# A change to a kernel

A Trainium2 kernel in raw Bass. Each change is traced through the code before it is run; then its result is given, and at the end why.

## The inputs

From the reference program:

~~~python
D_MODEL = 1024
BATCH = 1
SEQ = 256
DEPTH = 1
CTX_LEN = 256
GRID_W = 64
NORM_EPS = 1e-6
SGU_WIDTH = 1024
SGU_GROUPS = 8
SGU_GROUP_DIM = SGU_WIDTH // SGU_GROUPS
CHUNK = 128
TINY_DIM = 64
ATTN_BLOCK = 128
ROPE_BASE = 10000.0
NA_HEADS = 16
NA_HEAD_DIM = 32
NA_WIDTH = NA_HEADS * NA_HEAD_DIM
NA_ROWS = 8
NA_COLS = 16
N_EXPERTS = 64
TOP_K = 8
EXPERT_FF = 256
SHARED_FF = 256
ROUTE_SCALE = 2.5
EXPERT_BLOCK = 128
COL_U = 0
COL_V = COL_U + SGU_WIDTH
COL_TQ = COL_V + SGU_WIDTH
COL_TK = COL_TQ + TINY_DIM
COL_TV = COL_TK + TINY_DIM
COL_NQ = COL_TV + TINY_DIM
COL_NK = COL_NQ + NA_WIDTH
COL_NV = COL_NK + NA_WIDTH
COL_GA = COL_NV + NA_WIDTH
COL_GB = COL_GA + D_MODEL
IN_WIDTH = COL_GB + D_MODEL
DEPTH_2 = 2
HEAD_DIM = 64
SB_HEADS = 8
MOBA_HEADS = 8
SB_WIDTH = SB_HEADS * HEAD_DIM
MOBA_WIDTH = MOBA_HEADS * HEAD_DIM
SB_Q_BLOCK = 128
MOBA_BLOCK = 256
MOBA_TOPK = 3
MOBA_Q_CHUNK = 128
ROPE_THETA = 500000.0
ROPE_DIM = HEAD_DIM // 4
LN_EPS = 1e-5
def setup_inputs(seed=0):
    out = dict(first_inputs(seed))
    for name, value in second_inputs(seed + 1).items():
        if name != "x":
            out[name + "_2"] = value
    return out
def setup_inputs(seed=0):
    import zlib
    import numpy as np
    out = dict(_drawn_inputs(seed))
    spreads = {}
    factors = {'b_in': 4.1, 'sgu_ln_b': 8.0, 'na_rpb': 21.678}
    for name, (base, spread) in spreads.items():
        noise = np.random.default_rng([zlib.crc32(name.encode()), seed]).standard_normal(out[name].shape)
        drawn = base * np.exp(spread * noise) if base else spread * noise
        out[name] = __import__('jax').numpy.asarray(drawn.astype(out[name].dtype))
    for name, factor in factors.items():
        out[name] = (out[name] * factor).astype(out[name].dtype)
    return out
~~~

## The kernel

This version passes the check below. Parts that the changes do not touch are left out, as marked.

~~~python
from contextlib import ExitStack
import numpy as np
import concourse.bass as bass
from concourse import mybir
ALU = mybir.AluOpType
ACT = mybir.ActivationFunctionType
# ... lines 7 to 12 stand in the diff
TT = S // P
KT = D // P
CTX = 256
# ... lines 16 to 20 left out
TINY = 64
NH, NDH = 16, 32
NW = NH * NDH
NA_ROWS, NA_COLS = 8, 16
E = 64
# ... lines 26 to 31 stand in the diff
COL_GA = COL_NQ + 3 * NW
COL_GB = COL_GA + D
L2 = 2
# ... lines 35 to 38 left out
FT = DFF // P
ALPHA = (2 * L2) ** 0.25
CHUNK = 512
# ... lines 42 to 53 stand in the diff
def constants():
    c = np.zeros((P, N_CONST), np.float32)
    def put(name, value):
        at, n = CONST[name]
        c[:, at:at + n] = np.asarray(value, np.float32).reshape(P, n)
# ... lines 59 to 61 left out
    put("past01", k < q)
    put("future", np.where(k <= q, 0.0, MASKED))
    put("own_future", np.where(k < q, 0.0, MASKED))
# ... lines 65 to 70 stand in the diff
    inv = np.float32(10000.0) ** (-np.arange(quarter, dtype=np.float32) / np.float32(quarter))
    ang = (pos[:, :, None] * inv).astype(np.float32).reshape(TT, P, 2 * quarter).transpose(1, 0, 2)
    put("tcos", np.cos(ang))
# ... lines 74 to 79 left out
class Ring:
    def __init__(self, slots):
        self.slots = list(slots)
        self.at = 0
        self.count = {s: 0 for s in self.slots}
        self.place = {}
        self.owner = {s: None for s in self.slots}
        self.before = {}
        self.in_loop = None
    def take(self, key):
        s = self.slots[self.at % len(self.slots)]
        assert key not in self.place, key
        self.place[key] = (s, self.count[s], 0)
        self.before[key] = [self.owner[s]] if self.owner[s] is not None else []
        self.owner[s] = key
        self.count[s] += 1
        self.at += 1
        if self.in_loop is not None:
            self.in_loop[1].append(key)
    def loop(self):
        self.in_loop = (self.at, [], dict(self.count), dict(self.owner))
    def end_loop(self, iterations):
        at0, keys, start, owner0 = self.in_loop
        first = {}
        for key in keys:
            s, n, _ = self.place[key]
            self.place[key] = (s, n, self.count[s] - start[s])
            first.setdefault(s, key)
        for s, key in first.items():
            self.before[key] = self.before[key] + [("previous iteration", self.owner[s])]
        for s in self.slots:
            self.count[s] = start[s] + iterations * (self.count[s] - start[s])
        self.in_loop = None
# ... lines 113 to 118 left out
def plan():
    main, long, hold = Ring([0, 1, 2]), Ring([3, 4, 5, 6]), Ring([7])
    units = Ring(range(SLOTS))
    freed_by, sources, order = {}, {}, []
    def unit(key, job, *source):
        units.take(key)
        freed_by[key] = job
        sources[key] = source
        order.append(key)
    def chunk(key, job, *source):
        for half in range(2):
# ... lines 130 to 194 left out
    for n in range(2):
        chunk(("wo", n), ("wo", n, 1), "w_out", n * CHUNK)
        for t in range(TT):
            long.take(("wo", n, t))
    for g in range(4):
# ... lines 200 to 205 stand in the diff
    for f in range(2):
        main.take(("shg", f))
# ... lines 208 to 225 stand in the diff
        main.take(("l_xT", g))
    for name, at in (("qs", 0), ("ks", 1)):
# ... lines 228 to 282 left out
    banks = {**main.place, **long.place, **hold.place}
# ... lines 284 to 286 left out
LAYER_KEYS = ("l_in", "bs", "bm", "l_wo", "fg", "fu", "fd")
DVE_STEPS_PER_LAYER = 104
def build(nc, a):
    banks, units, freed_by, sources, order = plan()
    ctx = ExitStack()
    with ctx:
        def sb(name, *dims, dt=F32):
            return ctx.enter_context(nc.sbuf_tensor(name, [P, *dims], dt))
        sems = {}
        def sem(name):
            if name not in sems:
                sems[name] = ctx.enter_context(nc.semaphore(name))
            return sems[name]
        psum = [ctx.enter_context(nc.psum_tensor(f"bank{b}", [P, CHUNK], F32)) for b in range(8)]
        bank_full = [sem(f"bank_full{b}") for b in range(8)]
        bank_free = [sem(f"bank_free{b}") for b in range(8)]
        landed = [sem(f"weights_landed{s}") for s in range(SLOTS)]
# ... lines 304 to 311 stand in the diff
            return v
        class Columns:
            def __init__(self):
# ... lines 315 to 321 stand in the diff
        sc_col = cc.take(2 * KT)
        ada_b = cc.take(48)
# ... lines 324 to 326 left out
        in_b = cc.take(8)
        bs = cc.take(GROUPS)
# ... lines 329 to 338 stand in the diff
            if len(dims) == 3:
                return v.rearrange("p (a b c) -> p a b c", b=dims[1], c=dims[2])
            return v
# ... lines 342 to 360 left out
        h2, h2T = area(0, TT, D), area(2048, KT, S)
        y = area(4096, TT, D)
        act_ff = area(6144, 2, S)
# ... lines 364 to 371 stand in the diff
        qmT, kmT, vm = area(7168, 4, S), area(8192, 4, S), area(9216, TT, W2)
        gates = area(10240, 2, TT, D)
# ... lines 374 to 381 left out
        def bank(key):
            return psum[banks[key][0]]
        def wait_bank(eng, key, it=0):
            b, n, per = banks[key]
            if n or per:
                eng.wait_ge(bank_free[b], n + it * per)
        def wait_full(eng, key, it=0):
            b, n, per = banks[key]
            eng.wait_ge(bank_full[b], n + 1 + it * per)
        def wait_out(eng, key, it=0):
            b, n, per = banks[key]
            eng.wait_ge(bank_free[b], n + 1 + it * per)
        def full(ins, key):
# ... lines 395 to 400 stand in the diff
        def w(key, rows_, cols_):
            s = units.place[key][0]
            return ring[:, s, 0:rows_ * cols_].rearrange("p (k n) -> p k n", n=cols_)
# ... lines 404 to 406 left out
                pieces.append((col + n * CHUNK, CHUNK, (name, n, 1)))
        piece_of = {p[2][:-1]: i for i, p in enumerate(pieces)}
# ... lines 409 to 414 stand in the diff
                s = units.place[key][0]
                for before in units.before[key]:
                    back = before[0] == "previous iteration"
                    job = freed_by[before[1] if back else before]
                    at = (it - 1) if back else it
                    b, n, per = banks[job]
                    if back:
                        assert n + 1 > per, (key, job)
                    if per:
                        sp.wait_ge(bank_full[b], n + 1 + at * per)
                        sp.sem_inc(sem("slots_freed"), 1)
                    else:
                        sp.wait_ge(bank_full[b], n + 1)
                kind, *src = sources[key]
                if kind == "rows":
                    name, col, half = src
                    m = a[name][it] if name.endswith("_2") else a[name]
                    dst = w(key, 4, CHUNK)
                    view = m[half * CHUNK:(half + 1) * CHUNK, col:col + CHUNK]
                elif kind == "half":
                    name, col = src
                    m = a[name][it] if name.endswith("_2") else a[name]
                    dst, view = w(key, 4, CHUNK), m[:, col:col + CHUNK]
                elif kind == "tiny":
                    dst, view = w(key, KT, 3 * TINY), a["w_in"][:, COL_TQ:COL_NQ]
                elif kind == "ff":
                    name, col = src
                    m = a[name][it] if name.endswith("_2") else a[name]
                    dst, view = w(key, KT, FF), m[:, col:col + FF]
                elif kind == "down":
                    name, row = src
# ... lines 446 to 465 stand in the diff
                        load(key, layer)
            sp.wait_ge(sem("x_new"), TT + 2 * TT * L2)
            sp.dma_start(a["out"].rearrange("(t p) d -> p t d", p=P), x[:, :, :]).then_inc(sem("stored"), 16)
            sp.wait_ge(sem("stored"), 16)
        @block.gpsimd
        def _(pool):
# ... lines 472 to 487 left out
            for half in range(2):
                first = NA_ROWS - 1 - (TT - 1) * 2 - half
# ... lines 490 to 495 left out
            pool.dma_start(ln_g, bcast("sgu_ln_g", 0, D)).then_inc(sem("sgu_landed"), 16)
            pool.dma_start(ln_b, bcast("sgu_ln_b", 0, D)).then_inc(sem("sgu_landed"), 16)
# ... lines 498 to 502 left out
            nc.gpsimd.tensor_tensor(flat, flat, k("window").unsqueeze(1).to_broadcast([P, NH * DR, GRID_W]),
                                    ALU.add).then_inc(sem("posb_ready"), 1)
# ... lines 505 to 508 left out
            wait_out(pool, ("oaT", 3))
            wait_out(pool, ("obT", 1))
            pool.dma_start(fin_g, bcast("final_norm_g", 0, D)).then_inc(sem("fin_landed"), 16)
# ... lines 512 to 517 stand in the diff
                    row = a[name][layer]
                    pool.dma_start(ln[:, j, :], row.partition_broadcast(P)).then_inc(sem("ln_landed"), 16)
        def wait_weights_of_item(eng, i, it):
            if i < NI:
                eng.wait_ge(sem("stick_weights"), NI * it + i + 1)
            else:
                wait_out(eng, ("sc", i), it)
        @block.tensor
        def _(pe):
            mm = nc.tensor.matmul
            def turn(dst, src, m=P):
                return nc.tensor.transpose(dst, src, k("ident")[0:m, 0:m])
# ... lines 530 to 536 left out
            def token_major(key, left, t, units_, kts, it=0, cols_=CHUNK, done=True):
                wait_bank(pe, key, it)
                n = 0
                for uk in units_:
                    wait_weights(pe, uk, it)
                    wv = w(uk, kts, cols_)
# ... lines 543 to 547 left out
            def feature_major(key, right, tokens, units_, fts, it=0):
                wait_bank(pe, key, it)
                for s_, f in enumerate(fts):
                    for n in range(KT):
                        uk = units_[n // 4]
# ... lines 553 to 649 left out
            for t in range(TT):
                wait_out(pe, ("tO", t))
                pe.wait_ge(sem("v_normed"), t + 1)
                for n in range(2):
                    key = ("sg", t, n)
                    wait_bank(pe, key)
                    for g in range(4):
                        at = (4 * n + g) * P
# ... lines 658 to 687 left out
            pe.wait_ge(sem("h2_ready"), TT)
            for g in range(4):
                turn_tiles(("h2T", g), h2, g)
            for g in range(4):
                wait_out(pe, ("h2T", g))
# ... lines 693 to 699 left out
            def gate_up(key, right, gk, uk, f, f_in_unit, it=0):
                wait_bank(pe, key, it)
                for j, unit_key in enumerate((gk, uk)):
                    wait_weights(pe, unit_key, it)
                    for kt in range(KT):
# ... lines 705 to 727 stand in the diff
                    turn_tiles(("l_xT", g), x, g, layer)
                for g in range(4):
# ... lines 730 to 738 left out
                for i in range(2 * NI + 2):
# ... lines 740 to 762 left out
                    if i >= 2:
# ... lines 764 to 769 left out
                        for j in range(nh):
                            h, to = HEAD[h0 + j], (h0 + j) * DH2
                            for kt in range(kts):
                                at = (j * kts + kt) * P
# ... lines 774 to 828 left out
        def _(act):
# ... lines 830 to 858 left out
            for i in range(NA_STEPS + 1):
                if i < NA_STEPS:
# ... lines 861 to 863 left out
                    out(A(pr[:, i % 2, :], bank(("ns", i))[:, :], ACT.Exp, bias=cols_na[0][:, i:i + 1],
                          accum_out=cols_na[1][:, i:i + 1]), ("ns", i))
# ... lines 866 to 871 left out
            for which, (buf, name) in enumerate(((v_, "v"), (u_, "u"))):
                for t in range(TT):
                    for n in range(2):
                        wait_out(act, (name, n, t))
                    A(buf[:, t, :], buf[:, t, :], ACT.Gelu).then_inc(sem("gelu_done"), 1)
            act.wait_ge(sem("v_var"), 1)
            A(small[:, 20:22], small[:, 18:20], ACT.Sqrt).then_inc(sem("v_root"), 1)
            for buf, name in ((ga, "ga"), (gb, "gb")):
                for t in range(TT):
                    for n in range(2):
                        wait_out(act, (name, n, t))
                    A(buf[:, t, :], buf[:, t, :], ACT.Sigmoid).then_inc(sem("gates_done"), 1)
# ... lines 884 to 893 left out
            A(small[:, 26:28], small[:, 24:26], ACT.Sqrt).then_inc(sem("roots2"), 1)
            for g in range(4):
                wait_full(act, ("h2T", g))
                out(A(h2T[:, 2 * g:2 * g + 2, :].rearrange("p a b -> p (a b)"), bank(("h2T", g))[:, :], ACT.Copy), ("h2T", g))
            for t in range(TT):
                wait_full(act, ("rt", t))
                out(A(score[:, t, :], bank(("rt", t))[:, 0:E], ACT.Sigmoid), ("rt", t))
            def silus(job, it=0):
# ... lines 902 to 910 stand in the diff
                for g in range(4):
                    wait_full(act, ("l_xT", g), layer)
# ... lines 913 to 916 left out
                for i in range(2 * NI + 3):
# ... lines 918 to 934 left out
                    if i < NI:
                        wait_full(act, ("sc", i), layer)
                        A(es[:, i % 2, :], bank(("sc", i))[:, :], ACT.Abs).then_inc(sem("abs_ready"), 1)
                        act.wait_ge(sem("abs_ready"), NI * layer + i + 1)
                        A(es[:, i % 2, :], es[:, i % 2, :], ACT.Exp, scale=-1.0).then_inc(sem("exp_done"), 1)
                        act.wait_ge(sem("exp_done"), NI * layer + i + 1)
                        A(es[:, i % 2, :], es[:, i % 2, :], ACT.Ln, bias=1.0).then_inc(sem("ln_done"), 1)
# ... lines 942 to 974 left out
        def _(dve):
# ... lines 976 to 978 left out
            def step(ins, it=0):
                ins.then_inc(own, 1)
                count[0] += 1
                return ins
            def settle(it=None):
                dve.wait_ge(own, count[0] if it is None else count[0] + it * count[2])
# ... lines 985 to 1146 left out
                        out(V.tensor_copy(rows[:, v - 1, n * CHUNK:(n + 1) * CHUNK], bank(("row", v - 1, n))[:, :]), ("row", v - 1, n))
            for n in range(2):
                wait_full(dve, ("row", 3, n))
                out(V.tensor_copy(rows[:, 3, n * CHUNK:(n + 1) * CHUNK], bank(("row", 3, n))[:, :]), ("row", 3, n))
# ... lines 1151 to 1163 left out
            for n in range(2):
                for t in range(TT):
# ... lines 1166 to 1172 left out
                    V.tensor_tensor(mg[:, t, c], ga[:, t, c], gb[:, t, c], ALU.add).then_inc(sem("merged"), 1)
            for v in range(4):
                for n in range(2):
                    wait_out(dve, ("row", v, n))
# ... lines 1177 to 1194 left out
            for t in range(TT):
# ... lines 1196 to 1198 left out
                V.tensor_tensor(h2[:, t, :], h2[:, t, :], rows[:, 3, :], ALU.add).then_inc(sem("h2_ready"), 1)
            dve.wait_ge(sem("router_landed"), 32)
            for t in range(TT):
                wait_out(dve, ("rt", t))
                step(V.tensor_tensor(biased[:, t, :], score[:, t, :], rt_b, ALU.add))
# ... lines 1204 to 1225 stand in the diff
                    out(V.tensor_copy(y[:, t, n * CHUNK:(n + 1) * CHUNK], bank(("shd", n, t))[:, :]), ("shd", n, t))
# ... lines 1227 to 1246 stand in the diff
                step(V.tensor_tensor(x[:, t, :], x[:, t, :], y[:, t, :], ALU.add))
                settle()
# ... lines 1249 to 1259 left out
            for t in range(TT):
                V.scalar_tensor_tensor(out=x[:, t, :], in0=x[:, t, :], scalar=small[:, 34 + t:35 + t],
                                       in1=fin_g, op0=ALU.mult, op1=ALU.mult).then_inc(sem("x_new"), 1)
            dve.wait_ge(sem("x_new"), TT)
            before = count[0]
            count[2] = DVE_STEPS_PER_LAYER
            with dve.Fori(0, L2) as layer:
                def layer_norm(jobs, g, b, which):
# ... lines 1268 to 1276 left out
                    for t in range(TT):
# ... lines 1278 to 1280 left out
                        dve.sem_inc(sem("stats_read"), 1)
# ... lines 1282 to 1420 left out
def kernel(**inputs):
# ... lines 1422 to 1448 left out
    arrays, handles = {}, {}
    for name, value in data.items():
        value = np.ascontiguousarray(value)
        arrays["in_" + name] = value
# ... lines 1453 to 1458 stand in the diff
~~~

## The check

Each version is built for the chip and then run in the instruction-level simulator with its race detector on. The run must end, and the outputs must be finite and agree with the reference within bounds. A version can fail by a data race, a semaphore race, a deadlock, NaN or inf, wrong values, a read of memory that it has not written, or a refusal by the build. The simulator fills memory that was never written with NaN and refuses most reads of bytes that still belong to an earlier tile.

## Change 1, to the kernel above

~~~diff
--- before.py
+++ after.py
@@ -7,6 +7,7 @@
 AX_X = mybir.AxisListType.X
 F32 = mybir.dt.float32
 U32 = mybir.dt.uint32
+I32 = mybir.dt.int32
 P = 128
 D = 1024
 S = 256
@@ -26,6 +27,9 @@
 TOP_K = 8
 FF = 256
 ROUTE_SCALE = 2.5
+CAP = 80
+XB = 4
+ROUND = 3
 COL_U, COL_V, COL_TQ = 0, D, 2 * D
 COL_NQ = COL_TQ + 3 * TINY
 COL_NK, COL_NV = COL_NQ + NW, COL_NQ + 2 * NW
@@ -42,12 +46,13 @@
 MASKED = -1e30
 SLOTS = 9
 SLOT = 2048
+ARENA = 30464
 DR = 6
 CONST = {}
 _at = 0
 for _name, _n in [("ident", P), ("ones", P), ("past01", P), ("future", P), ("own_future", P),
                   ("window", GRID_W), ("zeros", S), ("tcos", TT * 32), ("tsin", TT * 32),
-                  ("pcos", TT * 8), ("psin", TT * 8)]:
+                  ("pcos", TT * 8), ("psin", TT * 8), ("earlier", P), ("slot", CAP), ("expert", E), ("token", TT)]:
     CONST[_name] = (_at, _n)
     _at += _n
 N_CONST = _at
@@ -65,6 +70,10 @@
     cq, ck = (np.arange(P) % GRID_W)[:, None], np.arange(GRID_W)[None, :]
     start = np.clip(cq - NA_COLS // 2, 0, GRID_W - NA_COLS)
     put("window", np.where((ck >= start) & (ck < start + NA_COLS), 0.0, MASKED))
+    put("earlier", q < k)
+    put("slot", np.broadcast_to(np.arange(1, CAP + 1), (P, CAP)))
+    put("expert", np.broadcast_to(np.arange(E), (P, E)))
+    put("token", np.arange(S).reshape(TT, P).T)
     tok = np.arange(S)
     quarter = TINY // 4
     pos = np.stack([tok // GRID_W, tok % GRID_W], -1).astype(np.float32)
@@ -200,6 +209,11 @@
         main.take(("h2T", g))
     for t in range(TT):
         main.take(("rt", t))
+    for t in range(TT):
+        main.take(("rk", t))
+    main.take(("cnt", 0))
+    for i in range(2):
+        hold.take(("ix", i))
     unit(("shg",), ("shg", 1), "ff", "w_sh_gate", 0)
     unit(("shu",), ("shg", 1), "ff", "w_sh_up", 0)
     unit(("shd",), ("shd", 1, 1), "down", "w_sh_down", 0)
@@ -208,18 +222,27 @@
     for n in range(2):
         for t in range(TT):
             long.take(("shd", n, t))
+    def expert_step(which, down_which, turn):
+        if which is not None:
+            unit(("eg", which), ("gu", which), "expert", "w_e_gate")
+            unit(("eu", which), ("gu", which), "expert", "w_e_up")
+            main.take(("gu", which))
+        if turn is not None:
+            for half in range(2):
+                main.take(("gT", turn, half))
+        if down_which is not None:
+            unit(("ed", down_which), ("yd", down_which, 1), "expert", "w_e_down")
+            for n in range(2):
+                long.take(("yd", down_which, n))
+    expert_step(None, None, "first")
+    expert_step("first", None, "second")
     for r in (main, long, units):
         r.loop()
-    unit(("eg",), ("eg", 1), "expert", "w_e_gate")
-    unit(("eu",), ("eg", 1), "expert", "w_e_up")
-    unit(("ed",), ("ed", 1, 1), "expert", "w_e_down")
-    for f in range(2):
-        main.take(("eg", f))
-    for n in range(2):
-        for t in range(TT):
-            long.take(("ed", n, t))
+    for j in range(ROUND):
+        expert_step(j, j, j)
     for r in (main, long, units):
-        r.end_loop(E)
+        r.end_loop((E - 1) // ROUND)
+    expert_step(None, "last", None)
     for r in (main, long, hold, units):
         r.loop()
     for g in range(4):
@@ -304,8 +327,13 @@
         ring = sb("weight_ring", SLOTS, SLOT)
         const = sb("const", N_CONST)
         x = sb("x", TT, D)
-        cols = sb("cols", 400)
-        arena = sb("arena", 30720)
+        cols = sb("cols", 440)
+        arena = sb("arena", ARENA)
+        token_of = sb("token_of", E + 1, dt=U32)
+        token_now = sb("token_now", ROUND, dt=U32)
+        row_of = sb("row_of", TT * TOP_K, dt=U32)
+        top_e = sb("top_e", TT * TOP_K, dt=U32)
+        counts = sb("counts", E + 1, dt=I32)
         def k(name, *dims):
             at, n = CONST[name]
             v = const[:, at:at + n]
@@ -315,7 +343,7 @@
                 self.at = 0
             def take(self, n):
                 self.at += n
-                assert self.at <= 400
+                assert self.at <= 440
                 return cols[:, self.at - n:self.at]
         cc = Columns()
         c_col = cc.take(2 * KT)
@@ -329,10 +357,11 @@
         small = cc.take(64)
         cols_na = cc.take(NA_STEPS), cc.take(NA_STEPS)
         mbn, mbs = cc.take(TT * H2), cc.take(TT * H2)
+        w_of, pos_of, row_f = (cc.take(TT * TOP_K) for _ in range(3))
         lnm, lnv = cc.take(2 * TT), cc.take(2 * TT)
         def area(at, *dims):
             n = int(np.prod(dims))
-            assert at + n <= 30720
+            assert at + n <= ARENA
             v = arena[:, at:at + n]
             if len(dims) == 2:
                 return v.rearrange("p (a b) -> p a b", b=dims[1])
@@ -364,8 +393,17 @@
         ffs = area(6656, 2, S)
         w_rt = area(7168, KT, E)
         rt_b = area(7680, E)
-        score, biased, rep, wt = (area(7744 + 128 * i, TT, E) for i in range(4))
+        score, biased, rep_, wt = (area(7744 + 128 * i, TT, E) for i in range(4))
         top = area(8256, TT, 8)
+        pos = area(8272, TT, E)
+        over = area(8400, TT, E)
+        xg = area(8704, ROUND, D)
+        xgT = area(11776, ROUND, KT * CAP)
+        sil = area(13696, ROUND, 2 * CAP)
+        hid = area(24576, ROUND, 2 * CAP)
+        ys = area(21504, ROUND, D)
+        onehot = area(19456, ROUND, TT * XB * CAP)
+        back = area(8704, 4, D)
         xT = area(0, KT, S)
         qsT, ksT, vs = area(2048, 4, S), area(3072, 4, S), area(4096, TT, W2)
         qk = area(5120, 2, TT, W2)
@@ -395,6 +433,11 @@
             ins.then_inc(bank_full[banks[key][0]], 1)
         def out(ins, key):
             ins.then_inc(bank_free[banks[key][0]], 1)
+        def wait_around(eng, first, key, it):
+            wait_out(eng, first)
+            b, n, per = banks[key]
+            assert n + 1 > per
+            eng.wait_ge(bank_free[b], n + 1 - per + it * per)
         def wait_weights(eng, key, it=0):
             s, n, per = units.place[key]
             eng.wait_ge(landed[s], 16 * (n + 1 + it * per))
@@ -409,6 +452,17 @@
         def wait_piece(eng, i):
             eng.wait_ge(sem(f"bias_landed{i % 2}"), 16 * (i // 2 + 1))
         block = ctx.enter_context(nc.Block())
+        def overflow(eng, body):
+            eng.wait_ge(sem("counts_ready"), 1)
+            most = eng.value_load(counts[0:1, E:E + 1], min_val=0, max_val=S)
+            with eng.If(most > CAP):
+                done = eng.alloc_register(f"over_done_{eng.engine.name}")
+                eng.reg_mov(done, 0)
+                with eng.Fori(0, E) as e:
+                    n = eng.value_load(counts[0:1, bass.ds(e, 1)], min_val=0, max_val=S)
+                    with eng.If(n > CAP):
+                        body(e, eng.snap(done, min_val=0, max_val=E - 1))
+                        eng.reg_add(done, done, 1)
         @block.sync
         def _(sp):
             def load(key, it=0):
@@ -446,20 +500,37 @@
                     m = a[name][it] if name.endswith("_2") else a[name]
                     dst, view = w(key, 2, D), m[row:row + FF, :]
                 else:
-                    view = a[src[0]][it]
+                    which = key[1]
+                    e = it if it is not None else 0
+                    if which == "last":
+                        e = E - 1
+                    elif which == "first":
+                        e = 0
+                    else:
+                        e = it * ROUND + which + (0 if src[0] == "w_e_down" else 1)
+                    view = a[src[0]][e].rearrange("(p k) n -> p k n", p=P)
                     dst = w(key, 2, D) if src[0] == "w_e_down" else w(key, KT, FF)
+                    sp.dma_start(dst, view).then_inc(landed[s], 16)
+                    return
                 sp.dma_start(dst, view.rearrange("(k p) n -> p k n", p=P)).then_inc(landed[s], 16)
             def is_expert(key):
                 return key[0] in ("eg", "eu", "ed")
             sp.dma_start(x[:, :, :], a["x"].rearrange("(t p) d -> p t d", p=P)).then_inc(sem("x_landed"), 16)
             sp.dma_start(cn, a["ctx"].rearrange("(t p) d -> p t d", p=P)).then_inc(sem("ctx_landed"), 16)
             for key in order:
-                if not is_expert(key) and key[0] not in LAYER_KEYS:
+                if key[0] not in LAYER_KEYS and (not is_expert(key) or key[1] == "first"):
                     load(key)
-            with sp.Fori(0, E) as e:
+            with sp.Fori(0, (E - 1) // ROUND) as it:
                 for key in order:
-                    if is_expert(key):
-                        load(key, e)
+                    if is_expert(key) and key[1] in range(ROUND):
+                        load(key, it)
+            load(("ed", "last"))
+            def loads(e, done):
+                sp.wait_ge(sem("over_tensor"), 6 * done + 1)
+                for j, (name, rows_, cols_) in enumerate((("w_e_gate", KT, FF), ("w_e_up", KT, FF), ("w_e_down", 2, D))):
+                    sp.dma_start(ring[:, j, :].rearrange("p (k n) -> p k n", n=cols_),
+                                 a[name][e].rearrange("(k p) n -> p k n", p=P)).then_inc(sem("over_landed"), 16)
+            overflow(sp, loads)
             with sp.Fori(0, L2) as layer:
                 for key in order:
                     if key[0] in LAYER_KEYS:
@@ -512,6 +583,38 @@
             wait_out(pool, ("h2T", 3))
             pool.dma_start(w_rt, a["w_router"].rearrange("(k p) n -> p k n", p=P)).then_inc(sem("router_landed"), 16)
             pool.dma_start(rt_b, bcast("b_router", 0, E)).then_inc(sem("router_landed"), 16)
+            def gather(e, slot):
+                nc.gpsimd.tensor_copy(token_now[0:CAP, slot:slot + 1], token_of[0:CAP, bass.ds(e, 1)])\
+                    .then_inc(sem("token_now_ready"), 1)
+                pool.wait_ge(sem("token_now_ready"), e + 1)
+                pool.sem_inc(sem("gathers_begun"), 1)
+                nc.gpsimd.indirect_dma_start(
+                    out=xg[0:CAP, slot, :], out_offset=None, in_=a["h2_rows"],
+                    in_offset=bass.IndirectOffsetOnAxis(ap=token_now[0:CAP, slot:slot + 1], axis=0),
+                ).then_inc(sem(f"gathered{slot}"), 16)
+            pool.wait_ge(sem("h2_stored"), 16)
+            wait_out(pool, ("ix", 0))
+            gather(0, 0)
+            gather(1, 1)
+            wait_out(pool, ("ix", 1))
+            with pool.Fori(0, (E - 1) // ROUND) as it:
+                for j in range(ROUND):
+                    b, n, per = banks[("gT", j, 1)]
+                    assert n + 1 > per
+                    pool.wait_ge(bank_full[b], n + 1 - per + it * per)
+                    if j:
+                        wait_full(pool, ("gT", ("first", "second")[j - 1], 1))
+                    gather(it * ROUND + j + 2, (j + 2) % ROUND)
+            pool.wait_ge(sem("row_of_ready"), 1)
+            for s_ in range(ROUND):
+                pool.wait_ge(sem(f"rows_stored{s_}"), 16 * (1 + len(range(s_, E, ROUND))))
+            for i in range(TT * TOP_K):
+                if i >= 4:
+                    pool.wait_ge(sem("row_added"), i - 3)
+                nc.gpsimd.indirect_dma_start(
+                    out=back[:, i % 4, :], out_offset=None, in_=a["expert_rows"].rearrange("e c d -> (e c) d"),
+                    in_offset=bass.IndirectOffsetOnAxis(ap=row_of[:, i:i + 1], axis=0),
+                ).then_inc(sem(f"returned{i % 4}"), 16)
             with pool.Fori(0, L2) as layer:
                 pool.wait_ge(sem("x_new"), TT + 2 * TT * layer)
                 for j, name in enumerate(("ln_mix_g_2", "ln_mix_b_2", "ln_ffn_g_2", "ln_ffn_b_2")):
@@ -705,23 +808,119 @@
                         last = mm(bank(key)[:, j * S:(j + 1) * S], w(unit_key, KT, FF)[:, kt, f_in_unit * P:(f_in_unit + 1) * P],
                                   right[:, kt, :], start=(kt == 0), stop=(kt == KT - 1))
                 full(last, key)
-            def expert(gk, uk, dk, gj, dj, hidden, it=0):
+            pe.wait_ge(sem("chosen"), TT)
+            for t in range(TT):
+                wait_bank(pe, ("rk", t))
+                for other in range(t + 1):
+                    last = mm(bank(("rk", t))[:, 0:E], k("earlier" if other == t else "ones"), rep_[:, other, :],
+                              start=(other == 0), stop=(other == t))
+                full(last, ("rk", t))
+            wait_bank(pe, ("cnt", 0))
+            for t in range(TT):
+                last = mm(bank(("cnt", 0))[:, 0:E], k("ones"), rep_[:, t, :], start=(t == 0), stop=(t == TT - 1))
+            full(last, ("cnt", 0))
+            for i, batches in enumerate((range(1), range(1, E // XB))):
+                wait_bank(pe, ("ix", i))
+                for b in batches:
+                    pe.wait_ge(sem("onehot_ready"), TT * (b + 1))
+                    for j in range(XB):
+                        for t in range(TT):
+                            at = (t * XB + j) * CAP
+                            last = mm(bank(("ix", i))[0:CAP, XB * b + j:XB * b + j + 1], onehot[:, b % ROUND, at:at + CAP],
+                                      k("token")[:, t:t + 1], start=(t == 0), stop=(t == TT - 1))
+                    if b == batches[-1]:
+                        last.then_inc(sem("slots_found"), 1)
+                    else:
+                        last.then_inc(sem("onehot_used"), 1)
+            for f in range(2):
+                gate_up(("shg", f), h2T, ("shg",), ("shu",), f, f)
+            for f in range(2):
+                wait_out(pe, ("shg", f))
+            wait_weights(pe, ("shd",))
+            for n in range(2):
+                for t in range(TT):
+                    key = ("shd", n, t)
+                    wait_bank(pe, key)
+                    for f in range(2):
+                        last = mm(bank(key)[:, :], ffs[:, f, t * P:(t + 1) * P],
+                                  w(("shd",), 2, D)[:, f, n * CHUNK:(n + 1) * CHUNK], start=(f == 0), stop=(f == 1))
+                    full(last, key)
+            def turn_rows(which, slot, it=0):
+                for half in range(2):
+                    key = ("gT", which, half)
+                    wait_bank(pe, key, it)
+                    for j in range(4):
+                        src = xg[0:CAP, slot, :].rearrange("c (p k) -> c k p", k=KT)[:, 4 * half + j, :]
+                        last = turn(bank(key)[:, j * CAP:(j + 1) * CAP], src, CAP)
+                    full(last, key)
+            def expert_hidden(which, slot, it=0):
+                key = ("gu", which)
+                wait_bank(pe, key, it)
+                for j, u in enumerate(("eg", "eu")):
+                    wait_weights(pe, (u, which), it)
+                    wv = w((u, which), KT, FF).rearrange("p k (m f) -> p k f m", f=2)
+                    for f in range(2):
+                        at = (2 * j + f) * CAP
+                        for kt in range(KT):
+                            last = mm(bank(key)[:, at:at + CAP], wv[:, kt, f, :], xgT[:, slot, kt * CAP:(kt + 1) * CAP],
+                                      start=(kt == 0), stop=(kt == KT - 1))
+                full(last, key)
+            def expert_down(which, slot, it=0):
+                wait_weights(pe, ("ed", which), it)
+                for n in range(2):
+                    key = ("yd", which, n)
+                    wait_bank(pe, key, it)
+                    for f in range(2):
+                        last = mm(bank(key)[0:CAP, :], hid[:, slot, f * CAP:(f + 1) * CAP],
+                                  w(("ed", which), 2, D)[:, f, n * CHUNK:(n + 1) * CHUNK], start=(f == 0), stop=(f == 1))
+                    full(last, key)
+            pe.wait_ge(sem("gathered0"), 16)
+            turn_rows("first", 0)
+            for half in range(2):
+                wait_out(pe, ("gT", "first", half))
+            expert_hidden("first", 0)
+            pe.wait_ge(sem("gathered1"), 16)
+            turn_rows("second", 1)
+            with pe.Fori(0, (E - 1) // ROUND) as it:
+                for j in range(ROUND):
+                    for half in range(2):
+                        if j:
+                            wait_out(pe, ("gT", j - 1, half), it)
+                        else:
+                            wait_around(pe, ("gT", "second", half), ("gT", ROUND - 1, half), it)
+                    expert_hidden(j, (j + 1) % ROUND, it)
+                    s_ = (j + 2) % ROUND
+                    pe.wait_ge(sem(f"gathered{s_}"), 16 * (it + (2 if s_ < 2 else 1)))
+                    turn_rows(j, s_, it)
+                    if j:
+                        wait_out(pe, ("gu", j - 1), it)
+                    else:
+                        wait_around(pe, ("gu", "first"), ("gu", ROUND - 1), it)
+                    expert_down(j, j, it)
+            wait_out(pe, ("gu", ROUND - 1), (E - 1) // ROUND - 1)
+            expert_down("last", 0)
+            def products(e, done):
+                pe.wait_ge(sem("over_landed"), 48 * (done + 1))
+                pe.wait_ge(sem("over_vector"), 6 * done + 1)
                 for f in range(2):
-                    gate_up((gj, f), h2T, gk, uk, f, f, it)
-                for f in range(2):
-                    wait_out(pe, (gj, f), it)
-                wait_weights(pe, dk, it)
+                    for j in range(2):
+                        wv = ring[:, j, :].rearrange("p (k n) -> p k n", n=FF)
+                        for kt in range(KT):
+                            last = mm(psum[f][:, j * S:(j + 1) * S], wv[:, kt, f * P:(f + 1) * P], h2T[:, kt, :],
+                                      start=(kt == 0), stop=(kt == KT - 1))
+                    last.then_inc(sem("over_tensor"), 1)
+                pe.wait_ge(sem("over_vector"), 6 * done + 3)
+                wv = ring[:, 2, :].rearrange("p (k n) -> p k n", n=D)
                 for n in range(2):
                     for t in range(TT):
-                        key = (dj, n, t)
-                        wait_bank(pe, key, it)
                         for f in range(2):
-                            last = mm(bank(key)[:, :], hidden[:, f, t * P:(t + 1) * P],
-                                      w(dk, 2, D)[:, f, n * CHUNK:(n + 1) * CHUNK], start=(f == 0), stop=(f == 1))
-                        full(last, key)
-            expert(("shg",), ("shu",), ("shd",), "shg", "shd", ffs)
-            with pe.Fori(0, E) as e:
-                expert(("eg",), ("eu",), ("ed",), "eg", "ed", ffs, e)
+                            last = mm(psum[2 + 2 * n + t][:, :], ffs[:, f, t * P:(t + 1) * P],
+                                      wv[:, f, n * CHUNK:(n + 1) * CHUNK], start=(f == 0), stop=(f == 1))
+                        last.then_inc(sem("over_tensor"), 1)
+            for n in range(2):
+                wait_out(pe, ("yd", "last", n))
+            pe.sem_inc(sem("over_tensor"), 1)
+            overflow(pe, products)
             with pe.Fori(0, L2) as layer:
                 pe.wait_ge(sem("x_new"), TT + 2 * TT * layer)
                 for g in range(4):
@@ -902,9 +1101,38 @@
                 for f in range(2):
                     wait_full(act, (job, f), it)
                     A(act_ff[:, f, :], bank((job, f))[:, 0:S], ACT.Silu).then_inc(sem("silu_done"), 1)
+            act.wait_ge(sem("h2_ready"), TT)
+            act.dma_start(a["h2_rows"].rearrange("(t p) d -> p t d", p=P), h2).then_inc(sem("h2_stored"), 16)
             silus("shg")
-            with act.Fori(0, E) as e:
-                silus("eg", e)
+            def rows_out(which, slot, it=0):
+                wait_full(act, ("gT", which, 0), it)
+                out(A(xgT[:, slot, 0:4 * CAP], bank(("gT", which, 0))[:, 0:4 * CAP], ACT.Copy), ("gT", which, 0))
+            def silu_of(which, slot, it=0):
+                wait_full(act, ("gu", which), it)
+                A(sil[:, slot, :], bank(("gu", which))[:, 0:2 * CAP], ACT.Silu).then_inc(sem("sil_done"), 1)
+            def output(which, slot, it, row):
+                act.wait_ge(sem(f"rows_stored{slot}"), 16 * (it + 1))
+                wait_full(act, ("yd", which, 0), it)
+                out(A(ys[0:CAP, slot, 0:CHUNK], bank(("yd", which, 0))[0:CAP, :], ACT.Copy), ("yd", which, 0))
+                for n in range(2):
+                    wait_out(act, ("yd", which, n), it)
+                act.dma_start(a["expert_rows"][row], ys[0:CAP, slot, :]).then_inc(sem(f"rows_stored{slot}"), 16)
+            for s_ in range(ROUND):
+                act.sem_inc(sem(f"rows_stored{s_}"), 16)
+            rows_out("first", 0)
+            silu_of("first", 0)
+            rows_out("second", 1)
+            with act.Fori(0, (E - 1) // ROUND) as it:
+                for j in range(ROUND):
+                    silu_of(j, (j + 1) % ROUND, it)
+                    rows_out(j, (j + 2) % ROUND, it)
+                    output(j, j, it, it * ROUND + j)
+            output("last", 0, (E - 1) // ROUND, E - 1)
+            def silus_over(e, done):
+                for f in range(2):
+                    act.wait_ge(sem("over_tensor"), 6 * done + 2 + f)
+                    A(act_ff[:, f, :], psum[f][:, 0:S], ACT.Silu).then_inc(sem("over_scalar"), 1)
+            overflow(act, silus_over)
             act.wait_ge(sem("sums3"), 1)
             A(small[:, 34:36], small[:, 32:34], ACT.Sqrt).then_inc(sem("roots3"), 1)
             with act.Fori(0, L2) as layer:
@@ -1204,22 +1432,71 @@
                 settle()
                 step(V.max(top[:, t, :], biased[:, t, :]))
                 settle()
-                step(V.match_replace(rep[:, t, :], top[:, t, :], biased[:, t, :], MASKED))
+                step(V.match_replace(rep_[:, t, :], top[:, t, :], biased[:, t, :], MASKED))
                 settle()
-                step(V.tensor_tensor(rep[:, t, :], rep[:, t, :], biased[:, t, :], ALU.not_equal))
+                step(V.tensor_tensor(rep_[:, t, :], rep_[:, t, :], biased[:, t, :], ALU.not_equal))
                 settle()
-                step(V.tensor_tensor_reduce(wt[:, t, :], rep[:, t, :], score[:, t, :], 1.0, 0.0, ALU.mult, ALU.add,
+                step(V.tensor_tensor_reduce(wt[:, t, :], rep_[:, t, :], score[:, t, :], 1.0, 0.0, ALU.mult, ALU.add,
                                             small[:, 28 + t:29 + t]))
                 settle()
                 step(V.reciprocal(small[:, 30 + t:31 + t], small[:, 28 + t:29 + t]))
                 settle()
                 step(V.tensor_scalar(wt[:, t, :], wt[:, t, :], small[:, 30 + t:31 + t], ROUTE_SCALE, ALU.mult, ALU.mult))
-                settle()
-            def hidden(job, base, it=0):
-                for f in range(2):
-                    dve.wait_ge(sem("silu_done"), base + f + 1 + 2 * it)
-                    out(V.tensor_tensor(ffs[:, f, :], act_ff[:, f, :], bank((job, f))[:, S:2 * S], ALU.mult), (job, f))
-            hidden("shg", 0)
+                V.max_index(top_e[:, t * TOP_K:(t + 1) * TOP_K], top[:, t, :], biased[:, t, :]).then_inc(sem("chosen"), 1)
+            dve.wait_ge(sem("chosen"), TT)
+            for t in range(TT):
+                wait_full(dve, ("rk", t))
+                out(V.scalar_tensor_tensor(out=pos[:, t, :], in0=bank(("rk", t))[:, 0:E], scalar=1.0, in1=rep_[:, t, :],
+                                           op0=ALU.add, op1=ALU.mult), ("rk", t))
+            wait_full(dve, ("cnt", 0))
+            step(V.tensor_reduce(small[:, 36:37], bank(("cnt", 0))[:, 0:E], AX_X, ALU.max))
+            out(V.tensor_copy(counts[:, 0:E], bank(("cnt", 0))[:, 0:E]), ("cnt", 0))
+            step(V.memset(token_of[:, :], 0))
+            settle()
+            V.tensor_copy(counts[:, E:E + 1], small[:, 36:37]).then_inc(sem("counts_ready"), 1)
+            for t in range(TT):
+                wait_out(dve, ("rk", t))
+            def onehots(b):
+                for t in range(TT):
+                    if b >= ROUND and b - ROUND >= 1:
+                        dve.wait_ge(sem("onehot_used"), b - ROUND)
+                    elif b == ROUND:
+                        dve.wait_ge(sem("slots_found"), 1)
+                    V.tensor_tensor(onehot[:, b % ROUND, t * XB * CAP:(t + 1) * XB * CAP].rearrange("p (e c) -> p e c", e=XB),
+                                    k("slot").unsqueeze(1).to_broadcast([P, XB, CAP]),
+                                    pos[:, t, XB * b:XB * (b + 1)].unsqueeze(2).to_broadcast([P, XB, CAP]),
+                                    ALU.is_equal).then_inc(sem("onehot_ready"), 1)
+            onehots(0)
+            dve.wait_ge(sem("slots_found"), 1)
+            out(V.tensor_copy(token_of[0:CAP, 0:XB], bank(("ix", 0))[0:CAP, 0:XB]), ("ix", 0))
+            for b in range(1, E // XB):
+                onehots(b)
+            dve.wait_ge(sem("slots_found"), 2)
+            out(V.tensor_copy(token_of[0:CAP, XB:E], bank(("ix", 1))[0:CAP, XB:E]), ("ix", 1))
+            for f in range(2):
+                dve.wait_ge(sem("silu_done"), f + 1)
+                out(V.tensor_tensor(ffs[:, f, :], act_ff[:, f, :], bank(("shg", f))[:, S:2 * S], ALU.mult), ("shg", f))
+            for t in range(TT):
+                at = t * TOP_K
+                step(V.tensor_copy(row_f[:, at:at + TOP_K], top_e[:, at:at + TOP_K]))
+                step(V.tensor_scalar(over[:, t, :], pos[:, t, :], float(CAP), None, ALU.is_gt))
+            settle()
+            for t in range(TT):
+                step(V.tensor_tensor(over[:, t, :], over[:, t, :], wt[:, t, :], ALU.mult))
+                for j in range(TOP_K):
+                    at = t * TOP_K + j
+                    for src, dst in ((pos, pos_of), (wt, w_of)):
+                        step(V.scalar_tensor_tensor(out=biased[:, t, :],
+                                                    in0=k("expert"), scalar=row_f[:, at:at + 1], in1=src[:, t, :],
+                                                    op0=ALU.is_equal, op1=ALU.mult, accum_out=dst[:, at:at + 1]))
+                        settle()
+            step(V.scalar_tensor_tensor(out=row_f, in0=row_f, scalar=float(CAP), in1=pos_of, op0=ALU.mult, op1=ALU.add))
+            step(V.tensor_scalar(pos_of, pos_of, float(CAP), None, ALU.is_le))
+            settle()
+            step(V.tensor_tensor(w_of, w_of, pos_of, ALU.mult))
+            step(V.scalar_tensor_tensor(out=row_f, in0=row_f, scalar=-1.0, in1=pos_of, op0=ALU.add, op1=ALU.mult))
+            settle()
+            V.tensor_copy(row_of[:, :], row_f).then_inc(sem("row_of_ready"), 1)
             for n in range(2):
                 for t in range(TT):
                     wait_full(dve, ("shd", n, t))
@@ -1227,20 +1504,48 @@
             for n in range(2):
                 for t in range(TT):
                     wait_out(dve, ("shd", n, t))
-            with dve.Fori(0, E) as e:
-                hidden("eg", 2, e)
+            def rows_out(which, slot, it=0):
+                wait_full(dve, ("gT", which, 1), it)
+                out(V.tensor_copy(xgT[:, slot, 4 * CAP:], bank(("gT", which, 1))[:, 0:4 * CAP]), ("gT", which, 1))
+            def hidden(which, slot, e, it=0):
+                dve.wait_ge(sem("sil_done"), e + 1)
+                out(V.tensor_tensor(hid[:, slot, :], sil[:, slot, :], bank(("gu", which))[:, 2 * CAP:4 * CAP], ALU.mult),
+                    ("gu", which))
+            def output(which, slot, it=0):
+                dve.wait_ge(sem(f"rows_stored{slot}"), 16 * (it + 1))
+                wait_full(dve, ("yd", which, 1), it)
+                out(V.tensor_copy(ys[0:CAP, slot, CHUNK:], bank(("yd", which, 1))[0:CAP, :]), ("yd", which, 1))
+            rows_out("first", 0)
+            hidden("first", 0, 0)
+            rows_out("second", 1)
+            with dve.Fori(0, (E - 1) // ROUND) as it:
+                for j in range(ROUND):
+                    hidden(j, (j + 1) % ROUND, it * ROUND + j + 1, it)
+                    rows_out(j, (j + 2) % ROUND, it)
+                    output(j, j, it)
+            output("last", 0, (E - 1) // ROUND)
+            dve.sem_inc(sem("over_vector"), 1)
+            def sums(e, done):
+                for f in range(2):
+                    dve.wait_ge(sem("over_scalar"), 2 * done + f + 1)
+                    V.tensor_tensor(ffs[:, f, :], act_ff[:, f, :], psum[f][:, S:2 * S], ALU.mult)\
+                        .then_inc(sem("over_vector"), 1)
                 for n in range(2):
                     for t in range(TT):
                         c = slice(n * CHUNK, (n + 1) * CHUNK)
-                        b, m, per = banks[("ed", n, t)]
-                        dve.wait_ge(bank_free[b], m + e * per)
-                        wait_full(dve, ("ed", n, t), e)
-                        out(V.scalar_tensor_tensor(out=y[:, t, c], in0=bank(("ed", n, t))[:, :],
-                                                   scalar=wt[:, t, bass.ds(e, 1)], in1=y[:, t, c],
-                                                   op0=ALU.mult, op1=ALU.add), ("ed", n, t))
-            for n in range(2):
-                for t in range(TT):
-                    wait_out(dve, ("ed", n, t), E - 1)
+                        dve.wait_ge(sem("over_tensor"), 6 * done + 4 + 2 * n + t)
+                        V.scalar_tensor_tensor(out=y[:, t, c], in0=psum[2 + 2 * n + t][:, :], scalar=over[:, t, bass.ds(e, 1)],
+                                               in1=y[:, t, c], op0=ALU.mult, op1=ALU.add).then_inc(sem("over_vector"), 1)
+                dve.wait_ge(sem("over_vector"), 6 * done + 7)
+            overflow(dve, sums)
+            for i in range(TT * TOP_K):
+                t = i // TOP_K
+                dve.wait_ge(sem(f"returned{i % 4}"), 16 * (i // 4 + 1))
+                if i % TOP_K:
+                    dve.wait_ge(sem("row_added"), i)
+                V.scalar_tensor_tensor(out=y[:, t, :], in0=back[:, i % 4, :], scalar=w_of[:, i:i + 1], in1=y[:, t, :],
+                                       op0=ALU.mult, op1=ALU.add).then_inc(sem("row_added"), 1)
+            dve.wait_ge(sem("row_added"), TT * TOP_K)
             for t in range(TT):
                 step(V.tensor_tensor(y[:, t, :], y[:, t, :], rows[:, 1, :], ALU.mult))
                 settle()
@@ -1453,6 +1758,8 @@
         handles[name] = nc.dram_tensor("in_" + name, value.shape, mybir.dt.from_np(value.dtype), kind="ExternalInput").ap()
     handles["out"] = nc.dram_tensor("out_0", (S, D), F32, kind="ExternalOutput").ap()
     handles["rpb_copies"] = nc.dram_tensor("rpb_copies", (GRID_W, data["na_rpb"].size), F32, kind="Internal").ap()
+    handles["h2_rows"] = nc.dram_tensor("h2_rows", (S, D), F32, kind="Internal").ap()
+    handles["expert_rows"] = nc.dram_tensor("expert_rows", (E, CAP, D), F32, kind="Internal").ap()
     build(nc, handles)
     r = run_bass_kernel_spmd(nc, [arrays], core_ids=[0])
     return r.results[0]["out_0"].reshape(1, S, D)
~~~

### Trace

1. The diff, in order.
   - Constants: `CAP = 80`, `XB = 4`, `ROUND = 3`, `ARENA = 30464`, and four new columns (`earlier`, `slot`, `expert`, `token`).
   - Plan: `rk`, `cnt`, `ix` and `gT`/`gu`/`yd` take banks, and the experts now run in 21 rounds of three with `first` and `last` outside the loop.
   - SBUF: five small integer tensors, with `cols` at 440. New arena views are `pos`, `over`, `xg`, `xgT`, `sil`, `hid`, `ys`, `onehot` and `back`.
   - Helpers: `wait_around` and `overflow`.
   - SP: new expert loads, then `load(("ed", "last"))` and the overflow loads.
   - Pool: 65 row gathers, then 16 gathers of results.
   - PE: ranks, counts, one-hot products, row transposes and experts on 80 rows.
   - ACT and DVE: copies out, SiLU, stores, indices and the weighted sum. DRAM: `h2_rows` and `expert_rows`.

2. Space, in bytes per partition.
   - The ring is 9·2048·4 = 73728.
   - `const` is (1120 + 274)·4 = 5576, `x` 8192, `cols` 1760 and the arena 121856.
   - The small tensors are 260 + 12 + 64 + 64 + 260 = 660.
   - The sum is 211772. The Trainium skill's SBUF page gives about 208 KiB, or 212992, after the descriptor scratch. It fits with about 1,200 to spare.

3. Do the arena views collide?
   - `pos` covers 8272–8400, `over` 8400–8528, `xg` 8704–11776, `xgT` 11776–13696 and `sil` 13696–14176.
   - `onehot` covers 19456–21376, `ys` 21504–24576 and `hid` 24576–25056.
   - `back` covers 8704–12800, over `xg` and part of `xgT`. Pool first waits for all of `rows_stored`, at 16·22, 16·21 and 16·21. The last store follows the last `yd`, which PE issues after its last reads of both views. This closes for PE.

4. One-hot ring, b = 0, 3, 4 and 15.
   - b = 3 waits `slots_found` 1, b = 4 waits `onehot_used` 1 (batch 1), and b = 15 waits 12 (batch 12).
   - PE waits `onehot_ready` 2(b + 1). Batches 1 to 14 give 14 increments of `onehot_used`, and batch 15 gives `slots_found` 2.
   - `token_of` is zeroed in all 65 columns and settled before the two copies into it. Column 64 therefore exists for the extra gather (it = 20, j = 2, e = 64). The counts agree.

5. Gathers.
   - Slot (j + 2) % 3 receives expert 3·it + j + 2.
   - For it = 0, j = 1 it is slot 0, guarded by the full count of `("gT", "first", 1)`. For j = 2 it is slot 1, guarded by `"second"`.
   - Later trips use `n + 1 - per + it * per`, the transpose of the previous iteration.
   - PE waits 16·(it + 2) for slots 0 and 1 and 16·(it + 1) for slot 2, which matches one gather per slot per trip. Closed.

6. Layout of the products.
   - Transposes take columns p·8 + k, and the gate and up weights load as `"(p k) n -> p k n"`, the same split.
   - Hidden column m·2 + f pairs with down row p·2 + k.
   - `gu` uses 320 of 512 columns: 0:160 for SiLU and 160:320 as the factor. Expert 63 has slot 63 % 3 = 0, as `expert_down("last", 0)` says. The layout is consistent.

7. `sil`, `hid` and `ys` reuse. PE's `expert_down(j)` waits for the previous `gu` to be released, so `hid` and `sil` three experts later are safe. `ys` waits `rows_stored` 16·(it + 1), where the preamble supplies the first 16, and 16·22 for the last (1 + 21 stores). It holds.

8. Weight slots. Does each load wait for the last reader of its slot?
   - In the loop there are nine units (`eg`, `eu`, `ed` times three) on `SLOTS = 9`, so each slot is used once per iteration.
   - An in-loop load has a `"previous iteration"` entry with `at = it - 1`. For `("eg", 0)` at it = 20 it waits for `("gu", 0)` of it = 19. That is right.

9. `load(("ed", "last"))` comes after the loop.
   - `at` has advanced by nine, so its slot is that of `("eg", 0)`.
   - `take` records `self.before[key] = [self.owner[s]]`, that is `("eg", 0)`, with no `"previous iteration"` entry because this key is taken outside any loop.
   - The job is `("gu", 0)`, whose `per` is 3: nine main takes on three banks.
   - The call leaves `it=0`, so `at = (it - 1) if back else it` is 0. The wait is `sp.wait_ge(bank_full[b], n + 1 + at * per)`, or n + 1.
   - The use that matters, iteration 20, gives n + 1 + 60.

10. Does another SP wait cover the missing 60 counts?
    - SP's last in-loop load is `("ed", 2)` at it = 20. It waits for `("yd", 2, 1)` of it = 19.
    - PE issues that product at the end of trip 19 and only then runs `expert_hidden(0)` of trip 20, which reads `("eg", 0)` with expert 61's gate weights.
    - Between that load and `load(("ed", "last"))` SP waits for nothing else, since n + 1 was met in trip 0.
    - The DMA for expert 63's down weights may therefore write the slot while PE reads expert 61's gate weights from it, or before. It is not even ordered behind the DMA that brings those gate weights: both increment `landed[s]`, and SP waits for neither. The DMA page states that DMAs through one engine are not ordered by the queue. Nothing printed closes this.

11. Could the layer loads of the passing code show that this form is harmless? Each slot's first layer key also carries a `"previous iteration"` entry. At layer 0 its value is n + 1 - per on a layer job's bank, a count close to what that bank holds when the expert loop ends. `("ed", "last")` has no such entry, so the earlier version does not excuse it.

12. Remaining places.
    - `ix` takes bank 7 twice, but its products increment `slots_found` and `onehot_used`, never `bank_full[7]`. Any later `hold` key awaited with `wait_full` would lack these two counts. The layer takes of `hold` are left out, so this stays open and comes later.
    - In `overflow`, SP's later layer loads do not wait for PE's last products. That matters only if an expert exceeds 80 rows.

13. The first thing met should be step 9: an unordered DMA write into a ring slot that PE still has to read, and that an earlier DMA also writes. The missing order holds on every schedule, while the bytes overlap only by timing. The shared `landed[s]` could be reported as a semaphore race instead, and the possible bank 7 stall lies later. The forecast is a data race on the weight ring at the end of the expert loop.

Verdict before the run: it fails with a data race (chance of passing: 17 in 100).

### Result

The version failed with a data race.

~~~text
RaceCondition: Single-core race (core 0)
WRITE(weight_ring) without proper synchronization with prior op READ(weight_ring) which is PE instruction #4038, but this WRITE is only synchronized with PE instructions through #4037. The current op is SDMA packets on HWDGE queue of SP (qSPDynamicHW) engines 0,1,2,3,4,5,6,7,8,9,10,11,12,13,14,15 (#253 on engine 0).
Prior Instruction I-2854 :  PE Matmult wait:S[weights_landed8]>=R[PE_tmp_2851] out=[dt.float32@bank0_set:[[512, 128], [1, 80]]] in=[dt.float32@arena_set+12416:[[30464, 128], [1, 80]], dt.float32@weight_ring_set+16384:[[18432, 128], [2, 128]]] start_tensor_calc=True stop_tensor_calc=False tile_size=(128, 128) tile_position=(0, 0) 
Current Instruction I-256 :  SP DMACopy out=[dt.float32@weight_ring_set+16384:[[18432, 128], [1, 2048]]] in=[dt.float32@in_w_e_down_set+16515072:[[2048, 128], [1, 2048]]] queue=qSPDynamicHW mode=Copy oob_is_err=True cce_op=AluOpType.bypass single_packet=False ant_dge_precooked=True  update:S[weights_landed8]+=16
~~~

## Trying a fix

Step 9. Offset 16384 is slot 8; I-256 loads expert 63's down weights, I-2854 reads `("eg", 0)`. The wait lacks 20·3 counts. Layer loads whose earlier owner is a looped expert slip likewise. `load` must use trip 20 for both; step 12's missing `bank_full[7]` counts are supplied too.

~~~diff
--- before.py
+++ after.py
@@ -472,4 +472,6 @@
                     job = freed_by[before[1] if back else before]
                     at = (it - 1) if back else it
+                    if not back and is_expert(before) and before[1] in range(ROUND):
+                        at = (E - 1) // ROUND - 1
                     b, n, per = banks[job]
                     if back:
@@ -833,4 +835,5 @@
                     else:
                         last.then_inc(sem("onehot_used"), 1)
+                pe.sem_inc(bank_full[banks[("ix", i)][0]], 1)
             for f in range(2):
                 gate_up(("shg", f), h2T, ("shg",), ("shu",), f, f)
~~~

Nine units on nine slots mean that no in-loop load has an untagged looped expert before it, so only the loads after the loop change: they wait n + 1 + 20·per. PE reaches that without the loads that wait. The two increments on bank 7 follow `wait_bank`, and data still waits on `slots_found`. The left-out layer code and the overflow branches, never reached by the failed run, remain the risk. Chance of passing: 70 in 100.

The patched version passed the check.

The pass bears out that `load(("ed", "last"))` needed trip 20's count; the patched version was not run on a chip. The patch cures that fault, giving up the early start of expert 63's load. The layer part and the bank 7 increments guess at left-out takes and were not tested alone. Still to mend: when an expert exceeds 80 rows, layer loads do not wait for `overflow`'s last products.

## Why change 1 failed

The rule is in the code: a load must wait for its slot's last read, so an owner from a finished loop counts with its last trip. The earlier kernel's SP loaded no unit between its expert loop and its layer loop. The Trainium skill's page "Trainium Architecture — The Big Picture" says that the engines run in parallel and synchronize only through semaphores, so a chip could overwrite expert 61's gate weights; not run.

The trace in hindsight. Steps 9 and 10 decided it, and their 60 missing counts, slot and expert 61 recount correctly.

Step 3 is false: it waits for "16·22, 16·21 and 16·21", but `1 + len(range(s_, E, ROUND))` gives 23, 22 and 22, so 16·23, 16·22 and 16·22. Its closing of `back` still stands, as those counts include the preamble increment.

Step 11 rests on left-out layer lines. The bank 7 doubt in step 12 rests on them too. Step 12's overflow remark holds from the printed lines: no wait of SP's layer loads counts `over_tensor`, in the patched version either.

To carry over. When a loop's slot is reused by a unit loaded after the loop, compute the wait value with the old owner's last iteration, not the new load's default index, unless another wait already orders the load after that iteration's last read. Compare it with the count that the last trip's reader leaves.
